# A change to a kernel

A Trainium2 kernel in raw Bass. Each change is traced through the code before it is run; then its result is given, and at the end why.

## The inputs

From the reference program:

~~~python
D_MODEL = 2048
BATCH = 1
SEQ = 256
DEPTH = 1
CHUNK = 64
N_MEM = 256
N_BRANCH = 3
D_CONV = D_MODEL // 2
CONV_WIDTH = 31
ATTN_HEAD_DIM = 64
D_ATTN = D_MODEL // 2
N_ATTN_HEADS = D_ATTN // ATTN_HEAD_DIM
LEFT_CHUNKS = 8
BAND = LEFT_CHUNKS + 1
MAX_REL = 256
N_MEM_HEADS = 4
D_MEM = D_MODEL // 2
MEM_HEAD_DIM = D_MEM // N_MEM_HEADS
D_FF = ((8 * D_MODEL // 3 + 255) // 256) * 256
FFN_CONV_WIDTH = 3
D_IN = 2 * D_CONV + 3 * D_ATTN + D_MEM + N_BRANCH * D_MODEL
SPLITS = (2 * D_CONV, 2 * D_CONV + 3 * D_ATTN, 2 * D_CONV + 3 * D_ATTN + D_MEM)
EPS = 1e-6
NEG_INF = -1e30
HEAD_DIM = 64
N_MIXERS = 4
HEADS_PER_MIXER = 8
GROUP_WIDTH = HEADS_PER_MIXER * HEAD_DIM
MIX_WIDTH = N_MIXERS * GROUP_WIDTH
N_HEADS_TOTAL = N_MIXERS * HEADS_PER_MIXER
SCALE = HEAD_DIM ** -0.5
REL_BUCKETS = 32
REL_MAX_DIST = 2048
DILATED_CONFIGS = ((128, 1), (512, 4), (2048, 16))
SWA_WINDOW = 128
SWA_KV_HEADS = 2
MOBA_BLOCK = 256
MOBA_TOPK = 3
NSA_KV_HEADS = 2
NSA_CMP_BLOCK = 32
def setup_inputs(seed=0):
    out = dict(first_inputs(seed))
    for name, value in second_inputs(seed + 1).items():
        if name != "x":
            out[name + "_2"] = value
    return out
def setup_inputs(seed=0):
    import zlib
    import numpy as np
    out = dict(_drawn_inputs(seed))
    spreads = {}
    factors = {'mem_norm_g': 7.987,
     'gate_b': 2.787,
     'conv_b': 2.804,
     'conv_ln_b': 5.496,
     'rel_bias': 4.691,
     'ffn_conv_b': 2.709,
     'norm1_g_2': 8.0,
     'norm2_g_2': 3.362,
     'nsa_pe_k_2': 8.0,
     'nsa_cmp_w1_k_2': 2.932,
     'nsa_cmp_w2_k_2': 2.779,
     'sinks_2': 64.0,
     'mix_norm_g_2': 8.0,
     'final_g_2': 7.968}
    for name, (base, spread) in spreads.items():
        noise = np.random.default_rng([zlib.crc32(name.encode()), seed]).standard_normal(out[name].shape)
        drawn = base * np.exp(spread * noise) if base else spread * noise
        out[name] = __import__('jax').numpy.asarray(drawn.astype(out[name].dtype))
    for name, factor in factors.items():
        out[name] = (out[name] * factor).astype(out[name].dtype)
    return out
~~~

## The kernel

This version passes the check below. Parts that the changes do not touch are left out, as marked.

~~~python
from contextlib import ExitStack, contextmanager
import numpy as np
import concourse.bass as bass
from concourse import mybir
F32 = mybir.dt.float32
F32R = mybir.dt.float32r
U32 = mybir.dt.uint32
ALU = mybir.AluOpType
ACT = mybir.ActivationFunctionType
AX = mybir.AxisListType
P = 128
S = 256
D = 2048
DC = D // P
HALF = D // 2
HC = HALF // P
# ... lines 17 to 19 left out
FC = DFF // P
G1 = FC // 4
# ... lines 22 to 25 left out
RAW = 4
SPL = 4
AHEAD = SPL - 1
POOLC = 75
SCRATCH = 2048
POOL_AT = SCRATCH + 128
# ... lines 32 to 38 left out
    for _, n, who in PHASES:
# ... lines 40 to 46 left out
BASE = {}
_at = 0
for _name, _n, _ in PHASES:
    BASE[_name] = _at
# ... lines 51 to 92 left out
class Tile:
    def __init__(self, k, i=None, n=0, body=None):
        self.k, self.i, self.n, self.body = k, i, n, k if body is None else body
    def __add__(self, m):
        return Tile(self.k + m, self.i, self.n, self.body)
    def plus(self, value, slope):
        return value if self.i is None else value + slope * self.i
    def count(self):
        return self.plus(self.k + 1, self.n)
    def emptied(self, who):
        if self.i is None:
            return OWN[:max(self.k + 1, 0)].count(who)
        each = OWN[self.body:self.body + self.n].count(who)
        if each == 0:
            return OWN[:self.k + 1 + self.n].count(who)
        return OWN[:self.k + 1 + self.n].count(who) - each + each * self.i
class Tally:
    def __init__(self, sem):
        self.sem, self.n, self.i, self.per = sem, 0, None, 0
# ... lines 112 to 123 left out
def wait(eng, sem, value):
    if not isinstance(value, int) or value > 0:
        eng.wait_ge(sem, value)
# ... lines 127 to 172 left out
    out, at = [], 0
    for kind, _, c in SECOND:
        out.append(at)
        at = at if (kind == "quad" and c < 3) or (kind == "three" and c < 2) else 1 - at
# ... lines 177 to 201 left out
NORMS = [("mem", 16), ("x", 16), ("lnmean", 8), ("lnvar", 8), ("ffn", 16), ("final", 16),
         ("norm1", 16), ("mixb", 4), ("mixd", 4), ("mixa", 4), ("mixc", 4), ("norm2", 16), ("final2", 16)]
NORM_AT = {n: k for k, (n, _) in enumerate(NORMS)}
# ... lines 205 to 212 left out
for _name, _ in NORMS:
# ... lines 214 to 217 left out
SPLITS = [("mem", 16), ("x", 16), ("oa", 8), ("om", 8), ("cv", 8), ("merged", 16), ("ffn", 16),
          ("norm1", 16), ("mixb", 4), ("mixd", 4), ("mixa", 4), ("mixc", 4), ("norm2", 16)]
SPLIT_AT, _at = {}, 0
for _name, _n in SPLITS:
    SPLIT_AT[_name] = (_at, _n)
# ... lines 223 to 230 stand in the diff
          cmpmask_d, tab_d, sinks_d, rbias_d, router_d, gd_d, w2_d, pe_d, grp_d, tri_d, out, fbias_d):
    with ExitStack() as ctx:
# ... lines 233 to 236 left out
        def sem(name):
            return ctx.enter_context(nc.semaphore(name))
        pool = sb("pool", [P, POOLC, S])
        xw_hi = nc.alloc_sbuf_tensor_at("xw_hi", [P, DC, P], F32R, offset=POOL_AT + 16 * 1024)
# ... lines 241 to 246 stand in the diff
        a_both = sb("a_both", [P, 2, DC, S], F32R)
        a_hi, a_lo = a_both[:, 0, :, :], a_both[:, 1, :, :]
        h_hi = sb("h_hi", [P, 4, S], F32R)
        h_lo = sb("h_lo", [P, 4, S], F32R)
# ... lines 251 to 254 left out
        rstd = sb("rstd", [P, S])
        var = sb("var", [P, S])
        mod = sb("mod", [P, 96])
# ... lines 258 to 263 left out
        psT = ps("psT", [P, 2, 1024])
# ... lines 265 to 271 left out
        landed = [sem(f"tile_landed{s}") for s in range(RAW)]
        hi_done, lo_done, used = sem("tile_hi_done"), sem("tile_lo_done"), sem("tile_multiplied")
        emptied = {"A": sem("sums_emptied_act"), "D": sem("sums_emptied_dve")}
        L = {n: sem(f"loaded_{n}") for n in
             ("par", "par_mem", "mem0", "mem1", "mem2", "mem3", "x", "x_again", "ident", "tables", "sinks", "cmp", "gd", "router", "crow")}
        names = ["ones_set", "squares_ready", "sums_part", "variance_ready", "std_ready", "normed_ready",
# ... lines 278 to 286 left out
                 "expert_turned", "expert_down", "group_out", "group_added", "rows_hi", "rows_lo",
# ... lines 288 to 297 stand in the diff
            at, width = PCOL[name]
            if j is None:
                return par[:, at:at + width]
            return par[:, at + j:at + j + n] if isinstance(j, int) else par[:, bass.ds(j + at, n)]
        def chunks(a, n):
            return pool[:, a:a + n, :]
        def flat(a, n):
            return pool[:, a:a + n, :].rearrange("p c s -> p (c s)")
        X, MEMX, KM, VM = 0, 16, 32, 40
        QM, Q, CV = 48, 56, 64
        K, V = 16, 24
        SQ = 64
        SQLN = 48
        WHOLE = 56
# ... lines 312 to 320 stand in the diff
        GELU = 64
# ... lines 322 to 325 left out
        GDRAW, RRAW = 60, 60
# ... lines 327 to 332 stand in the diff
        _cols = [0]
# ... lines 334 to 340 left out
        zero = col(1)
# ... lines 342 to 358 left out
        def _(sp):
            def load_tile(t):
                wait(sp, lo_done, (t + -RAW).count())
                sp.dma_start(raw[:, t.k % RAW, :], tiles[t.k if t.i is None else t.i * t.n + t.k])\
                    .then_inc(landed[t.k % RAW], 16)
# ... lines 364 to 381 left out
            def load_tiles(first, end):
                with sp.Fori(0, (end - first) // 4) as i:
                    for k in range(4):
                        load_tile(Tile(first + k, i, 4))
            def load_piece(k, p):
                sp.dma_start(raw[:, k, 512 * p:512 * p + 512], tiles[k, :, 512 * p:512 * p + 512])\
                    .then_inc(pieces_landed[k][p], 16)
            for g in range(4):
                sp.dma_start(chunks(MEMX + 4 * g, 4), mem_d[:, 4 * g:4 * g + 4, :]).then_inc(L[f"mem{g}"], 16)
                load_piece(0, g)
            for p in range(4):
# ... lines 393 to 399 stand in the diff
                    sp.wait_ge(W["masks_set"], 1)
                for u in local_ticks(n - 6, 0, len(LOCAL_UNITS)) + local_ticks(n - 6, 1, len(LOCAL_UNITS)):
                    load_bias(LOCAL_UNITS, u, 4, SC1)
# ... lines 403 to 429 stand in the diff
                    if u == 0:
                        sp.wait_ge(W["bias_rows_stored"], 16)
                    load_bias(SECOND_UNITS, u, 20, SC2)
            sp.wait_ge(W["group_ids"], 1)
            group = [sp.value_load(idx_big[0:1, 0:1], min_val=0, max_val=3)]
            t = BASE["moe"]
            wait(sp, lo_done, t - RAW + 1)
# ... lines 437 to 443 stand in the diff
                    t = Tile(at + k)
                    if t.k == BASE["moe"]:
                        continue
                    wait(sp, lo_done, (t + -RAW).count())
                    sp.dma_start(raw[:, t.k % RAW, :], tiles[group[s] * 48 + (BASE["moe"] + 12 * j + 4 * part + k)])\
                        .then_inc(landed[t.k % RAW], 16)
# ... lines 450 to 463 left out
        def _(act):
# ... lines 465 to 524 left out
            def last_square(name, c, src, sq):
                if c == 0:
                    act.wait_ge(W["lanes_added"], 3 * RUN.index(name) + 2)
                nc.scalar.activation(pool[:, sq + 4 + c, :], pool[:, src + 12 + c, :], ACT.Square)\
                    .then_inc(W["last_squares"], 1)
            def gain_square(g, c):
                if c == 0 and g > 1:
                    act.wait_ge(W["gain_lanes"], g - 1)
                ins = nc.scalar.activation(pool[:, GAIN_SQ + 4 * (g % 2) + c, :], pool[:, H + 4 * g + c, :], ACT.Square,
                                           scale=pc("final_norm_g", 4 * g + c))
                if g == 3:
                    ins.then_inc(W["gain_last_squares"], 1)
                elif c == 3:
# ... lines 538 to 545 stand in the diff
                for c in range(DC):
                    pair_waits(name, c)
                    nc.scalar.activation(a_hi[:, c, :], pool[:, src + c, :], ACT.Identity, bias=bias[:, c:c + 1])\
                        .then_inc(W["act_hi_ready"], 1)
            def std(name):
                act.wait_ge(W["variance_ready"], NORM_AT[name] + 1)
                nc.scalar.activation(var[:, :], var[:, :], ACT.Sqrt).then_inc(W["std_ready"], 1)
            def hi(name, src, dst, bias=None, pre=None, part=None):
                for c in range(SPLIT_AT[name][1]) if part is None else part:
                    if pre:
                        act.wait_ge(W["normed_ready"], PRE_AT[pre] + c + 1)
                    nc.scalar.activation(a_hi[:, dst + c, :], one(name, src, c), ACT.Identity,
                                         bias=zero if bias is None else bias[:, c:c + 1])\
# ... lines 559 to 587 left out
            def mem_hi(g):
                for c in range(4 * g, 4 * g + 4):
                    nc.scalar.activation(a_hi[:, c, :], pool[:, MEMX + c, :], ACT.Identity, bias=zero,
                                         scale=pc("mem_norm_g", c)).then_inc(W["act_hi_ready"], 1)
# ... lines 592 to 607 left out
            for k in range(HC):
# ... lines 609 to 619 left out
                if k == 4:
                    act.wait_ge(L["x"], 16)
                if 4 <= k < 7:
                    group_squares("x", k - 4, X, SQ)
                if k == 7:
# ... lines 625 to 630 stand in the diff
            hi("x", X, 0, pre="x", part=range(12, 16))
            linear("qm", HC, QM, 1.0 / 16)
# ... lines 633 to 636 left out
            with act.Fori(0, HC // 4) as i:
                for k in range(4):
# ... lines 639 to 641 left out
                    nc.scalar.activation(pool[:, bass.ds(i * 4 + (K + k), 1), :], src, ACT.Identity, bias=zero,
                                         scale=upper_half)
                    nc.scalar.activation(pool[:, bass.ds(i * 4 + (KM + k), 1), :], src, ACT.Identity, bias=zero,
                                         scale=lower_half).then_inc(W["lower_copied"], 1)
# ... lines 646 to 658 left out
            def gate_sigmoid(n):
                t = Tile(BASE["gates"] + n)
                act.wait_ge(emptied["D"], t.emptied("D"))
                nc.scalar.activation(pool[:, gate_slot(n), :], pool[:, gate_slot(n), :], ACT.Sigmoid,
                                     bias=pc("gate_b", n)).then_inc(W["gate_done"], 1)
# ... lines 664 to 697 left out
            for k in range(HC):
                lower_pair("ym", k)
                if k == 1:
                    std("lnvar")
                    for c in range(HC):
                        act.wait_ge(W["normed_ready"], PRE_AT["lnvar"] + c + 1)
                        nc.scalar.activation(cv[:, c, :], cv[:, c, :], ACT.Silu,
                                             bias=pc("ln_b", c)).then_inc(W["cv_silu"], 1)
# ... lines 706 to 714 left out
            for k in range(4, HC):
                act.wait_ge(W["merged_ready"], HC + k + 1)
                if k == 4:
                    act.wait_ge(used, BASE["wo"])
                hi("merged", B1, -8, part=range(2 * k, 2 * k + 2))
            nc.scalar.activation(warm_root, zero, ACT.Sqrt)
            for k in range(DC):
                split(Tile(BASE["wo"] + k) + AHEAD)
                act.wait_ge(emptied["D"], OWN[:BASE["wo"] + k + 1].count("D"))
                if k >= 12:
                    last_square("ffn", k - 12, H, SQ)
                elif k % 4 == 3:
# ... lines 727 to 735 stand in the diff
                nc.scalar.activation(us[:, k, 2:2 + S], psT[:, (t + k).k % 2, S:2 * S], ACT.Copy).then_inc(W["ffn_lower"], 1)
            def up_last_tap(t, k, g, half):
                f = 8 * g + (4 * half + k)
                act.wait_ge(emptied["D"], (t + k).emptied("D"))
                nc.scalar.activation(pool[:, YS + k, :], us[:, k, 2:2 + S], ACT.Identity, scale=pc("fconv_w", 2 * 88 + f),
                                     bias=pc("fconv_b", f)).then_inc(W["ffn_y"], 1)
            def up_silu(k, g, half):
                act.wait_ge(W["taps_done"], 8 * g + (4 * half + k + 1))
                nc.scalar.activation(pool[:, YS + k, :], pool[:, YS + k, :], ACT.Silu).then_inc(W["silu_done"], 1)
            def hidden_hi(t, g):
                act.wait_ge(W["pairs_read"], 4 * g + 6)
                act.wait_ge(used, t.count())
                nc.scalar.activation(h_hi[:, :, :], chunks(HF, 4), ACT.Copy).then_inc(W["hidden_hi"], 1)
            def ffn_groups():
                b = BASE["ffn"]
                for n in range(8):
# ... lines 752 to 758 stand in the diff
                def ffn_group(i, b8, last):
                    for n in range(12):
# ... lines 761 to 763 left out
                        if last and n == 11:
                            act.wait_ge(W["pairs_read"], 4 * G1 + 1)
# ... lines 766 to 788 left out
                for k in range(4):
# ... lines 790 to 800 left out
                    for c in range(4):
                        if c < 3:
                            act.wait_ge(W["tail_chunk"], c + 1)
                        else:
# ... lines 805 to 812 stand in the diff
                .then_inc(W["std_ready"], 1)
# ... lines 814 to 816 left out
            hi_shifted("norm1", PRE, mod[:, 0:16])
# ... lines 818 to 820 left out
            act.wait_ge(L["gd"], 16)
# ... lines 822 to 842 left out
            for n, (kind, dest, x) in enumerate(SECOND):
# ... lines 844 to 870 left out
                elif kind == "rows":
                    act.wait_ge(used, t.count())
                    sums = psT[:, SLOT2[n], 0:S]
                    if dest - K2 in SECOND_KEYS:
                        nc.scalar.activation(pool[:, dest, :], sums, ACT.Identity, bias=zero, scale=upper_half)
                        nc.scalar.activation(pool[:, SECOND_KEYS[dest - K2], :], sums, ACT.Identity, bias=zero,
                                             scale=lower_half).then_inc(emptied["A"], 1)
# ... lines 878 to 888 left out
            for g in range(4):
# ... lines 890 to 892 left out
                for c in range(4 * g, 4 * g + 4):
# ... lines 894 to 899 left out
                    nc.scalar.activation(pool[:, PRE + c, :], pool[:, H + c, :], ACT.Identity, bias=zero,
                                         scale=scale2[:, c:c + 1]).then_inc(W["pre_ready"], 1)
# ... lines 902 to 913 left out
            t = Tile(BASE["moe"])
# ... lines 915 to 921 stand in the diff
                                     ACT.Copy).then_inc(W["expert_hi"] if p < 3 else hi_done, 1)
# ... lines 923 to 1052 left out
        def _(pe):
            def idle_products(n, into=None):
                for _ in range(n):
                    nc.tensor.matmul(psS[:, 1, 0:P] if into is None else into, ones[:, :], ones[:, :],
                                     start=True, stop=True)
            def begin(t):
                pe.wait_ge(lo_done, t.count())
                for who in "AD":
                    wait(pe, emptied[who], (t + -2).emptied(who))
            def three(ps_out, w, x_hi, x_lo, k, first, last):
                slot = w.k % SPL
                wh, wl = w_hi[:, slot, k * P:k * P + P], w_lo[:, slot, k * P:k * P + P]
                nc.tensor.matmul(ps_out, wh, x_hi, start=first, stop=False)
                nc.tensor.matmul(ps_out, wh, x_lo, start=False, stop=False)
                return nc.tensor.matmul(ps_out, wl, x_hi, start=False, stop=last)
            def chunk_split(name, k):
                if name:
                    pe.wait_ge(W["act_lo_ready"], SPLIT_AT[name][0] + k + 1)
# ... lines 1071 to 1080 left out
            def long_product(t, k, at=0):
                dst = psT[:, t.k % 2, 0:2 * S].rearrange("p (h s) -> p h s", h=2)
                nc.tensor.matmul(dst, w_hi[:, t.k % SPL, k * P:k * P + P], a_both[:, :, (k + at) % DC, :],
                                 start=k == 0, stop=False)
# ... lines 1085 to 1093 stand in the diff
                        last = short_product(t, x, at)
                last.then_inc(used, 1)
            def wide_half(t, half, fresh=None, at=0, done=None):
                if half == 0:
                    begin(t)
# ... lines 1099 to 1204 left out
            def run_last(name, c, sq, into=psN):
                pe.wait_ge(W["last_squares"], 4 * RUN.index(name) + c + 1)
                last = nc.tensor.matmul(into, ones[:, :], pool[:, sq + 4 + c, :], start=False,
                                        stop=c == 3 and name not in ("final", "final2"))
                if c == 3 and name != "final2":
                    last.then_inc(W["sums_part"], 3)
# ... lines 1211 to 1236 left out
                                last = nc.tensor.matmul(dst[:, 0:NCMP], q, keys_c[unit["half"]], start=True, stop=True)
# ... lines 1238 to 1352 left out
            with pe.Fori(0, 2) as i:
                for k in range(4):
                    wide_twos(Tile(BASE["wo"] + 4 + k, i, 4), 8)
            for k in range(4):
                wide_twos(Tile(BASE["wo"] + 12 + k), 8)
                if k == 1:
# ... lines 1359 to 1379 stand in the diff
                    for k in range(4):
                        wide_twos(t + k)
# ... lines 1382 to 1807 left out
        def _(dve):
# ... lines 1809 to 1811 left out
            def lo(t):
                if t.i is None and t.k >= NT:
                    return
                dve.wait_ge(hi_done, t.count())
                nc.vector.tensor_tensor(w_lo[:, t.k % SPL, :], raw[:, t.k % RAW, :],
                                        w_hi[:, t.k % SPL, :].bitcast(F32), ALU.subtract).then_inc(lo_done, 1)
# ... lines 1818 to 1825 left out
            def root(name, width, src=psN):
# ... lines 1827 to 1831 left out
                nc.vector.reciprocal(rstd[:, :], var[:, :]).then_inc(W["rstd_ready"], 1)
                dve.wait_ge(W["rstd_ready"], ROOT_AT[name] + 1)
            def root_both():
                dve.wait_ge(W["gain_sums"], 1)
                nc.vector.tensor_scalar(var[:, :], psN, 1.0 / D, EPS, ALU.mult, ALU.add)\
                    .then_inc(W["variance_ready"], 1)
                dve.wait_ge(W["variance_ready"], NORM_AT["final"] + 1)
                nc.vector.scalar_tensor_tensor(pool[:, VAR2, :], var[:, :], EPS * D, psM, ALU.mult, ALU.add)\
                    .then_inc(W["variance_ready"], 1)
# ... lines 1841 to 1854 stand in the diff
                        continue
                    dve.wait_ge(W["act_hi_ready"], SPLIT_AT[name][0] + 2 * p + 2)
                    nc.vector.tensor_tensor(a_lo[:, 2 * p:2 * p + 2, :], chunks(src + 2 * p, 2),
                                            a_hi[:, 2 * p:2 * p + 2, :].bitcast(F32), ALU.subtract)\
                        .then_inc(W["act_lo_ready"], 2)
            def normed(name, src, dst, gain, part=None):
                for c in range(dict(NORMS)[name]) if part is None else part:
                    nc.vector.scalar_tensor_tensor(one(name, dst, c), one(name, src, c), gain[:, c:c + 1],
                                                   rstd[:, :], ALU.mult, ALU.mult).then_inc(W["normed_ready"], 1)
# ... lines 1864 to 1957 left out
                    nc.vector.tensor_copy(pool[:, KM + k, :], psT[:, t.k % 2, 0:S]).then_inc(emptied["D"], 1)
# ... lines 1959 to 1985 left out
                    nc.vector.tensor_copy(rcol, psP[:, 0:2]).then_inc(W["rstd_columns_copied"], 1)
# ... lines 1987 to 1990 left out
            for k in range(1, 4):
                lo(Tile(BASE["vm"] + k) + AHEAD)
                normed("x", X, X, pc("mix_norm_g"), range(6 * k - 6, min(6 * k, DC)))
            for k in range(4):
                lo(Tile(BASE["vm"] + 4 + k) + AHEAD)
                if k:
                    act_lo("x", X, 0, part=range(4 * k - 4, 4 * k))
# ... lines 1998 to 2014 stand in the diff
            with dve.Fori(0, HC // 4) as i:
                for k in range(4):
                    t = Tile(BASE["k"] + k, i, 4)
                    lo(t + AHEAD)
                    dve.wait_ge(W["lower_copied"], i * 4 + (2 * HC + k + 1))
# ... lines 2020 to 2025 left out
            for n in range(2 * HC):
# ... lines 2027 to 2030 left out
                glu = pool[:, GLU + n % 4, :]
                nc.vector.tensor_tensor(glu, psT[:, t.k % 2, 0:S], glu, ALU.add).then_inc(emptied["D"], 1)
# ... lines 2033 to 2063 left out
                    nc.vector.tensor_tensor(gate, psT[:, t.k % 2, 0:S], gate, ALU.add).then_inc(emptied["D"], 1)
# ... lines 2065 to 2075 left out
                    nc.vector.tensor_tensor(whole, halves[:, :, 0, :], whole, ALU.add).then_inc(emptied["D"], 1)
# ... lines 2077 to 2088 left out
            nc.vector.tensor_scalar(rstd[:, :], psN, 1.0 / HALF, None, ALU.mult).then_inc(W["variance_ready"], 1)
# ... lines 2090 to 2101 left out
            for k in range(HC):
                gated("yc", B0, B1, [k])
                if 2 <= k <= 5:
# ... lines 2105 to 2142 stand in the diff
                f = 8 * g + (4 * half + k)
                dve.wait_ge(W["ffn_y"], 8 * g + (4 * half + k + 1))
                y = pool[:, YS + k, :]
                link(nc.vector.scalar_tensor_tensor(y, us[:, k, 1:1 + S], pc("fconv_w", 88 + f), y, ALU.mult, ALU.add))
# ... lines 2147 to 2155 left out
                nc.vector.tensor_tensor(a, psT[:, (t + k).k % 2, :], a, ALU.add).then_inc(emptied["D"], 1)
            def hidden_lo(g):
                dve.wait_ge(W["hidden_hi"], g + 1)
                nc.vector.tensor_tensor(h_lo[:, :, :], chunks(HF, 4), h_hi[:, :, :].bitcast(F32), ALU.subtract)\
                    .then_inc(W["hidden_lo"], 1)
                dve.wait_ge(W["hidden_lo"], g + 1)
# ... lines 2162 to 2179 stand in the diff
                            elif n <= 4:
# ... lines 2181 to 2206 left out
                ffn_group(G1 - 2, Tile(b + 8 + 12 * (G1 - 2)), True)
                up_taps(3, G1 - 1, 1)
                up_pair(3, G1 - 1, 1)
                dve.wait_ge(W["hidden_hi"], G1)
# ... lines 2211 to 2217 stand in the diff
                link(nc.vector.tensor_tensor(gain1[:, :], scale1[:, :], pc("final_norm_g"), ALU.mult))
# ... lines 2219 to 2223 left out
                for k in range(4):
# ... lines 2225 to 2242 left out
                    for g in (2, 3) if k == 3 else (k,):
                        ins = nc.vector.tensor_tensor(chunks(PRE + 4 * g, 4), chunks(H + 4 * g, 4),
                                                      gain1[:, 4 * g:4 * g + 4].unsqueeze(2).to_broadcast([P, 4, S]),
# ... lines 2246 to 2252 stand in the diff
            lo(Tile(BASE["two"] + 2))
            dve.wait_ge(W["gd_hi"], 1)
            hl = h_lo[:, :, :].rearrange("p c s -> p (c s)")
            hh = h_hi[:, :, :].rearrange("p c s -> p (c s)").bitcast(F32)
            nc.vector.tensor_tensor(hl[:, 0:384], flat(GDRAW, 2)[:, 0:384], hh[:, 0:384], ALU.subtract)\
                .then_inc(W["gd_lo"], 1)
            def cmp_in(r):
                wait(dve, W["cmp_lo"], r)
                src = pool[:, V2 + 8 if r else K2 + 9, :]
                into = flat(KP, 2)[:, 0:480].rearrange("p (c n) -> p c n", c=DC)
                for j in range(2):
                    rows = src[64 * j:64 * j + 64, :].rearrange("p (m c q) -> p q c m", c=8, q=2)
# ... lines 2265 to 2280 left out
                nc.vector.tensor_copy(c_x, psT[0:2 * NCMP, SLOT2[n], 0:P]).then_inc(emptied["D"], 1)
# ... lines 2282 to 2618 left out
        def _(pl):
# ... lines 2620 to 2644 left out
            def lanes(name, sq, lane):
                LANES["lanes_added"] = name
                for g in range(3):
                    pl.wait_ge(W["squares_ready"], SQ_AT[name] + g + 1)
                    lane_group(g, sq, lane, "lanes_added")
            pl.dma_start(sinks, sinks_d.partition_broadcast(P)).then_inc(L["sinks"], 16)
            pl.dma_start(rb, rbias_d.partition_broadcast(P)).then_inc(L["sinks"], 16)
            pl.dma_start(grp, grp_d[:, 0:NE]).then_inc(L["sinks"], 16)
            pl.dma_start(iota, grp_d[:, NE:2 * NE]).then_inc(L["sinks"], 16)
# ... lines 2654 to 2659 stand in the diff
                nc.gpsimd.memset(pool[0:64, SC1[2] + 2 * slot, 64:P], NEG)
# ... lines 2661 to 2664 left out
            for c in range(1, HC):
                pl.wait_ge(W["conv_done"], c + 1)
                wait(pl, W["conv_lane"], c - 1)
                nc.gpsimd.tensor_tensor(var[:, :], cv[:, 0, :] if c == 1 else var[:, :], cv[:, c, :], ALU.add)\
                    .then_inc(W["conv_lane"], 1)
            at = SQ_AT["lnvar"]
            for g in range(2):
                pl.wait_ge(W["squares_ready"], at + g + 1)
# ... lines 2673 to 2675 left out
            nc.gpsimd.tensor_tensor(pool[:, SQLN, :], pool[:, SQLN, :], pool[:, SQLN + 4, :], ALU.add)\
# ... lines 2677 to 2686 stand in the diff
            pl.dma_start(flat(Q2 + 3, 2)[0:32, :], maskrow_d).then_inc(L["tables"], 16)
            pl.wait_ge(W["hidden_lo"], G1)
            pl.dma_start(flat(28, 1)[:, 0:64], w2_d[0]).then_inc(L["cmp"], 16)
            pl.dma_start(flat(28, 1)[:, 64:P], w2_d[0]).then_inc(L["cmp"], 16)
            pl.dma_start(flat(28, 1)[:, P:P + 64], w2_d[1]).then_inc(L["cmp"], 16)
            for j in range(2):
                pl.dma_start(flat(29, 1)[64 * j:64 * j + 64, 0:64], pe_d).then_inc(L["cmp"], 16)
# ... lines 2694 to 2762 left out
    ca, cg, q, k, qm, gates = t[0:8], t[8:16], t[16:24], t[24:32], t[40:48], np.concatenate([t[80:96], t[48:80]])
# ... lines 2764 to 2767 left out
    part = [two[:, o[n]:o[n + 1]] for n in range(17)]
# ... lines 2769 to 2793 left out
    out["ada_tiles"] = a["ada_w_2"][0].T.reshape(96, P, 2048)
# ... lines 2795 to 2829 left out
~~~

## The check

Each version is built for the chip and then run in the instruction-level simulator with its race detector on. The run must end, and the outputs must be finite and agree with the reference within bounds. A version can fail by a data race, a semaphore race, a deadlock, NaN or inf, wrong values, a read of memory that it has not written, or a refusal by the build. The simulator fills memory that was never written with NaN and refuses most reads of bytes that still belong to an earlier tile.

## Change 1, to the kernel above

~~~diff
--- before.py
+++ after.py
@@ -223,8 +223,10 @@
     _at += _n
 def split_end(name):
     return sum(SPLIT_AT[name])
-ADA_FIRST = 6
+ADA_HEAD = 13
 ADA_EACH = 9
+ADA_LAST = 2
+ADA_LANDED = [16 * (ADA_HEAD - ADA_HEAD // 2), 16 * (ADA_HEAD // 2), 0]
 def ada_place(k):
     return None if k % 4 == 3 else k - k // 4
 def build(nc, tiles, ada_tiles, x_d, mem_d, params_d, crow_d, rel_rev, onehot_d, maskrow_d, ident_d,
@@ -241,6 +243,8 @@
         xw_lo = nc.alloc_sbuf_tensor_at("xw_lo", [P, DC, P], F32R, offset=POOL_AT + 24 * 1024)
         ident_r = nc.alloc_sbuf_tensor_at("ident_r", [P, P], F32R, offset=POOL_AT + 48 * 1024)
         pt_r = nc.alloc_sbuf_tensor_at("pt_r", [P, 3, S], F32R, offset=POOL_AT + 71 * 1024)
+        u_hi = nc.alloc_sbuf_tensor_at("u_hi", [P, DC, S], F32R, offset=POOL_AT + 16 * 1024)
+        u_lo = nc.alloc_sbuf_tensor_at("u_lo", [P, DC - 4, S], F32R, offset=POOL_AT + 52 * 1024)
         raw = sb("raw", [P, RAW, 2048])
         w_hi = sb("w_hi", [P, SPL, 2048], F32R)
         w_lo = sb("w_lo", [P, SPL, 2048], F32R)
@@ -288,10 +292,10 @@
                  "gate_lower", "gate_whole", "up_lower", "scattered", "scatter_added", "output_stored", "final_ready", "masks_set", "c_act",
                  "mean_sums", "lanes_added", "ffn_lower", "ffn_y", "gates_half", "lower_copied", "lower_pairs", "gated_product", "gate_done", "glu_done", "wo_added", "pool_step", "last_squares", "gain_squares", "gain_lanes",
                  "gain_last_squares", "gain_sums", "rstd_ready", "normed_pairs", "tail_chunk",
-                 "carried", "pre_ready", "rstd_columns", "rstd_columns_copied", "conv_lane", "centred_lane", "first_hi", "first_lo"]
+                 "carried", "pre_ready", "rstd_columns", "rstd_columns_copied", "conv_lane", "centred_lane", "first_hi", "first_lo",
+                 "raw_hi", "raw_lo"]
         W = {n: sem(n) for n in names}
-        pieces_landed = [[sem(f"first_piece{k}_{p}") for p in range(4)] for k in range(2)]
-        expert_piece = [sem(f"expert_piece{p}") for p in range(3)]
+        pieces_landed = [[sem(f"piece{k}_{p}_landed") for p in range(4)] for k in range(2)]
         bias_landed = [sem(f"bias_landed{i}") for i in range(2)]
         ada_landed = [sem(f"ada_landed{i}") for i in range(3)]
         def pc(name, j=None, n=1):
@@ -312,9 +316,10 @@
         GLU = 44
         B0, B1, B2 = 0, 16, 32
         H = 32
-        ADA, CROW = (0, 8, 62), 52
-        US, YS, HF = 20, 25, 48
-        LANE, GAIN_SQ, FINAL_LANE, GAIN_LANE = 72, 62, 70, 71
+        ADA, CROW = (0, 8, 16), 52
+        ADA_EARLY, CROW_EARLY = (24, 64), 16
+        US, YS, HF = 62, 67, 48
+        LANE, GAIN_SQ, FINAL_LANE, GAIN_LANE = 72, 16, 71, 74
         VAR2, RSTD2 = 16, 17
         PRE = 0
         KP, SQM, GSIG, RSIG = 30, 24, 62, 63
@@ -327,6 +332,8 @@
         slots = flat(CV, 11)[:, 0:(HC + 1) * (S + PAD)].rearrange("p (c s) -> p c s", c=HC + 1)
         hp = slots[:, 1:HC + 1, :]
         cv = slots[:, 0:HC, 0:S]
+        def raw_low(c):
+            return u_lo[:, c, :] if c < DC - 4 else h_lo[:, c - (DC - 4), :]
         def one(name, src, c):
             return cv[:, c, :] if name in ("cv", "lnvar") else pool[:, src + c, :]
         us = flat(US, 5)[:, 0:4 * (S + 2)].rearrange("p (c s) -> p c s", c=4)
@@ -393,7 +400,19 @@
                 load_piece(1, p)
             for k in range(2, 4):
                 load_tile(Tile(k))
-            load_tiles(4, BASE["glu"] + 4)
+            load_tiles(4, 16)
+            for n in range(16, 32):
+                load_tile(Tile(n))
+                j = n - 16
+                if j == 0:
+                    sp.wait_ge(W["act_lo_ready"], split_end("mem"))
+                    sp.wait_ge(W["last_squares"], 4)
+                if j == 1:
+                    sp.wait_ge(W["variance_ready"], NORM_AT["x"] + 1)
+                if j < ADA_HEAD:
+                    wait(sp, W["ada_done"], j - 1)
+                    sp.dma_start(flat(ADA_EARLY[j % 2], 8), ada_tiles[j]).then_inc(ada_landed[j % 2], 16)
+            load_tiles(32, BASE["glu"] + 4)
             for n in range(4, 24):
                 load_tile(Tile(BASE["glu"] + n))
                 if n == 6:
@@ -403,27 +422,26 @@
             load_tiles(BASE["gates"] + 8, BASE["ffn"] + 4)
             def load_ada(j, slot, i=None):
                 if i is None:
-                    wait(sp, W["ada_done"], j - 2)
+                    sp.wait_ge(W["ada_done"], ADA_HEAD + j - 2)
                 else:
-                    sp.wait_ge(W["ada_done"], i * ADA_EACH + (j - 2))
-                sp.dma_start(flat(ADA[slot], 8), ada_tiles[j if i is None else i * ADA_EACH + j])\
+                    sp.wait_ge(W["ada_done"], i * ADA_EACH + (ADA_HEAD + j - 2))
+                sp.dma_start(flat(ADA[slot], 8), ada_tiles[ADA_HEAD + j if i is None else i * ADA_EACH + (ADA_HEAD + j)])\
                     .then_inc(ada_landed[slot], 16)
-            sp.wait_ge(W["act_lo_ready"], split_end("ffn"))
             f0 = BASE["ffn"]
             for f in range(4, 12):
                 load_tile(Tile(f0 + f))
-                load_ada(f - 4, (f - 4) % 3)
-            def ffn_loads(t, i, end):
+                if f == 8:
+                    sp.wait_ge(W["act_lo_ready"], split_end("ffn"))
+                if f > 9:
+                    load_ada(f - 10, f - 10)
+            with sp.Fori(0, G1 - 2) as i:
                 for k in range(12):
-                    load_tile(t + k)
+                    load_tile(Tile(f0 + 12 + k, i, 12))
                     if ada_place(k) is not None:
-                        n = ada_place(k)
-                        if end is None or 8 + n + ADA_EACH * end < 96:
-                            j = 8 + n + (0 if end is None else ADA_EACH * end)
-                            load_ada(j, j % 3, i)
-            with sp.Fori(0, G1 - 2) as i:
-                ffn_loads(Tile(f0 + 12, i, 12), i, None)
-            ffn_loads(Tile(f0 + 12 * (G1 - 1)), None, G1 - 2)
+                        j = ADA_LAST + ada_place(k)
+                        load_ada(j, j % 3, i)
+            for k in range(12):
+                load_tile(Tile(f0 + 12 * (G1 - 1) + k))
             for n in range(len(SECOND)):
                 load_tile(Tile(BASE["two"] + n))
                 for u in ticks_at(n - 6, 0, N_UNITS) + ticks_at(n - 6, 1, N_UNITS):
@@ -437,7 +455,7 @@
             for p in range(4):
                 sp.dma_start(raw[:, t % RAW, 512 * p:512 * p + 512],
                              tiles[group[0] * 48 + t][:, 512 * p:512 * p + 512])\
-                    .then_inc(expert_piece[p] if p < 3 else landed[t % RAW], 16)
+                    .then_inc(pieces_landed[0][p] if p < 3 else landed[t % RAW], 16)
             def load_expert(at, e, part):
                 s, j = EXPERTS[e]
                 for k in range(4):
@@ -538,8 +556,8 @@
                     ins.then_inc(W["gain_squares"], 1)
             def pair_waits(name, c):
                 act.wait_ge(W["normed_pairs"], 8 * FAST.index(name) + c // 2 + 1)
-            def hi_pairs(name, src):
-                for c in range(0, DC, 2):
+            def hi_pairs(name, src, part):
+                for c in part:
                     pair_waits(name, c)
                     nc.scalar.activation(a_hi[:, c:c + 2, :], chunks(src + c, 2), ACT.Copy).then_inc(W["act_hi_ready"], 2)
             def hi_shifted(name, src, bias):
@@ -625,6 +643,8 @@
                     for c in range(4):
                         last_square("x", c, X, SQ)
             std("x")
+            act.wait_ge(L["crow"], 16)
+            nc.scalar.activation(flat(CROW_EARLY, 8), flat(CROW_EARLY, 8), ACT.Silu).then_inc(W["c_act"], 1)
             act.wait_ge(W["rstd_columns_copied"], 1)
             token_major("vm", VM, then=("x", X), scale=rcol)
             act.wait_ge(used, BASE["qm"])
@@ -727,9 +747,11 @@
                     group_squares("ffn", k // 4, H, SQ)
                 nc.scalar.activation(pool[:, PRE + k, :], pool[:, H + k, :], ACT.Identity, bias=zero,
                                      scale=pc("ffn_norm_g", k)).then_inc(W["pre_ready"], 1)
+                if k == 0:
+                    act.wait_ge(W["act_lo_ready"], split_end("merged"))
+                nc.scalar.activation(u_hi[:, k, :], pool[:, H + k, :], ACT.Identity, bias=zero,
+                                     scale=pc("ffn_norm_g", k)).then_inc(W["raw_hi"], 1)
             std("ffn")
-            act.wait_ge(used, BASE["ffn"])
-            hi_pairs("ffn", PRE)
             def up_lower(t, k, g, half):
                 act.wait_ge(W["pairs_read"], 4 * g + (2 * half + k // 2 + 1))
                 act.wait_ge(used, (t + k).count())
@@ -752,7 +774,15 @@
                     half, k = n // 4, n % 4
                     t = Tile(b + 4 * half)
                     split(t + k + AHEAD)
-                    up_lower(t, k, 0, half)
+                    if n == 0:
+                        act.wait_ge(used, BASE["ffn"])
+                    if n < 4:
+                        hi_pairs("ffn", PRE, (4 * n, 4 * n + 2))
+                    else:
+                        up_lower(t, k, 0, half)
+                    if n == 7:
+                        act.wait_ge(L["crow"], 32)
+                        nc.scalar.activation(flat(CROW, 8), flat(CROW, 8), ACT.Silu).then_inc(W["c_act"], 1)
                     if n in (2, 4, 6):
                         up_silu((n - 1) % 4, 0, (n - 1) // 4)
                     up_last_tap(t, k, 0, half)
@@ -805,8 +835,6 @@
                             act.wait_ge(emptied["D"], OWN[:b + 12 * G1].count("D"))
                         last_square("final", c, H, US)
                         gain_square(3, c)
-            act.wait_ge(L["crow"], 16)
-            nc.scalar.activation(flat(CROW, 8), flat(CROW, 8), ACT.Silu).then_inc(W["c_act"], 1)
             ffn_groups()
             act.wait_ge(W["variance_ready"], NORM_AT["norm1"] + 1)
             nc.scalar.activation(pool[:, VAR2, :], pool[:, VAR2, :], ACT.Sqrt, bias=zero, scale=1.0 / D)\
@@ -915,7 +943,7 @@
             wait(act, used, (t + -SPL).count())
             for p in range(4):
                 if p < 3:
-                    act.wait_ge(expert_piece[p], 16)
+                    act.wait_ge(pieces_landed[0][p], 32)
                 else:
                     act.wait_ge(landed[t.k % RAW], 16 * (t.k // RAW + (t.k % RAW > 1)))
                 nc.scalar.activation(w_hi[:, t.k % SPL, 512 * p:512 * p + 512], raw[:, t.k % RAW, 512 * p:512 * p + 512],
@@ -1085,9 +1113,10 @@
             def short_product(t, k, at=0):
                 return nc.tensor.matmul(psT[:, t.k % 2, 0:S], w_lo[:, t.k % SPL, k * P:k * P + P],
                                         a_hi[:, (k + at) % DC, :], start=False, stop=k == DC - 1)
-            def wide_twos(t, at=0):
+            def wide_twos(t, at=0, fresh=None):
                 begin(t)
                 for k in range(0, DC, 2):
+                    chunk_split(fresh, k + 1)
                     for x in (k, k + 1):
                         long_product(t, x, at)
                     for x in (k, k + 1):
@@ -1359,21 +1388,20 @@
                     run_lane("ffn", LANE)
                 if k:
                     run_last("ffn", k - 1, SQ)
-            run_last("ffn", 3, SQ)
-            idle_products(14)
             def ffn_groups():
                 b = BASE["ffn"]
-                begin(Tile(b))
-                begin(Tile(b + 1))
-                for k in range(DC):
-                    chunk_split("ffn", k)
-                    for m in range(2):
-                        long_product(Tile(b + m), k)
-                    for m in range(2):
-                        last = short_product(Tile(b + m), k)
-                        if k == DC - 1:
-                            last.then_inc(used, 1)
-                for k in range(2, 8):
+                for m in range(4):
+                    t = Tile(b + m)
+                    begin(t)
+                    for k in range(DC):
+                        if m == 0:
+                            pe.wait_ge(W["raw_lo"], k + 1)
+                        last = three(psT[:, t.k % 2, 0:S], t, u_hi[:, k, :], raw_low(k), k, k == 0, k == DC - 1)
+                        if m == 0 and k == 6:
+                            run_last("ffn", 3, SQ)
+                    last.then_inc(used, 1)
+                wide_twos(Tile(b + 4), fresh="ffn")
+                for k in range(5, 8):
                     wide_twos(Tile(b + k))
                 with pe.Fori(0, G1 - 1) as i:
                     t = Tile(b + 8, i, 12)
@@ -1841,14 +1869,14 @@
                 dve.wait_ge(W["std_ready"], NORM_AT["final"])
                 nc.vector.reciprocal(pool[:, RSTD2, :], pool[:, VAR2, :]).then_inc(W["rstd_ready"], 1)
                 dve.wait_ge(W["rstd_ready"], ROOT_AT["norm1"] + 1)
-            def by_pairs(name, src, rows, bias=None):
+            def by_pairs(name, src, rows, bias=None, part=range(8)):
                 def scaled(p):
                     pair = chunks(src + 2 * p, 2)
                     nc.vector.tensor_tensor(pair, pair, rows.unsqueeze(1).to_broadcast([P, 2, S]), ALU.mult)\
                         .then_inc(W["normed_pairs"], 1)
-                scaled(0)
-                for p in range(8):
-                    if p < 7:
+                scaled(part[0])
+                for p in part:
+                    if p < part[-1]:
                         scaled(p + 1)
                     if bias is not None:
                         act_lo(name, src, 0, bias=bias, part=range(2 * p, 2 * p + 2))
@@ -1998,17 +2026,24 @@
             act_lo("x", X, 0, part=range(12, 16))
             def join(src, dst, scale):
                 nc.vector.scalar_tensor_tensor(dst, src, scale, dst, ALU.mult, ALU.add).then_inc(emptied["D"], 1)
-            def joined(name, at, dest, scale):
-                with dve.Fori(0, HC // 4) as i:
-                    for k in range(4):
-                        t = Tile(BASE[name] + k, i, 4)
-                        lo(t + AHEAD)
-                        dve.wait_ge(W["lower_copied"], i * 4 + (at + k + 1))
-                        join(psT[:, t.k % 2, 0:S], pool[:, bass.ds(i * 4 + (dest + k), 1), :], scale)
-            joined("qm", 0, QM, 1.0 / 16)
+            def early_ada(j):
+                dve.wait_ge(ada_landed[j % 2], 16 * (j // 2 + 1))
+                buf = flat(ADA_EARLY[j % 2], 8)
+                nc.vector.tensor_tensor_reduce(out=buf, in0=buf, in1=flat(CROW_EARLY, 8), scale=1.0, scalar=0.0,
+                                               op0=ALU.mult, op1=ALU.add, accum_out=mod[:, j:j + 1])\
+                    .then_inc(W["ada_done"], 1)
+            dve.wait_ge(W["c_act"], 1)
+            for n in range(HC):
+                t = Tile(BASE["qm"] + n)
+                lo(t + AHEAD)
+                dve.wait_ge(W["lower_copied"], n + 1)
+                join(psT[:, t.k % 2, 0:S], pool[:, QM + n, :], 1.0 / 16)
+                early_ada(n)
             for n in range(HC):
                 t = Tile(BASE["q"] + n)
                 lo(t + AHEAD)
+                if n < ADA_HEAD - HC:
+                    early_ada(HC + n)
                 dve.wait_ge(W["lower_copied"], HC + n + 1)
                 join(psT[:, t.k % 2, 0:S], pool[:, Q + n, :], 1.0 / 8)
                 attend(MEM_UNITS, 0, SC1, QM, mem_ticks(n, 1, 8))
@@ -2105,38 +2140,41 @@
                     act_lo("merged", B1, 8, part=range(2 * k - 4, 2 * k - 2))
             act_lo("merged", B1, -8, part=range(8, DC))
             dve.wait_ge(L["x_again"], 16)
-            with dve.Fori(0, DC // 4) as i:
-                for k in range(4):
-                    t = Tile(BASE["wo"] + k, i, 4)
-                    dve.wait_ge(used, t.count())
-                    h = pool[:, bass.ds(4 * i + (H + k), 1), :]
-                    nc.vector.tensor_tensor(h, psT[:, t.k % 2, S:2 * S], h, ALU.add).then_inc(W["wo_added"], 1)
-                    dve.wait_ge(W["wo_added"], i * 4 + (k + 1))
-                    nc.vector.tensor_tensor(h, psT[:, t.k % 2, 0:S], h, ALU.add).then_inc(emptied["D"], 1)
+            for k in range(DC):
+                t = Tile(BASE["wo"] + k)
+                dve.wait_ge(used, t.count())
+                h = pool[:, H + k, :]
+                nc.vector.tensor_tensor(h, psT[:, t.k % 2, S:2 * S], h, ALU.add).then_inc(W["wo_added"], 1)
+                dve.wait_ge(W["wo_added"], k + 1)
+                nc.vector.tensor_tensor(h, psT[:, t.k % 2, 0:S], h, ALU.add).then_inc(emptied["D"], 1)
+                if k < DC - 1:
                     lo(t + AHEAD)
+                dve.wait_ge(W["raw_hi"], k + 1)
+                nc.vector.scalar_tensor_tensor(raw_low(k), h, pc("ffn_norm_g", k), u_hi[:, k, :].bitcast(F32),
+                                               ALU.mult, ALU.subtract).then_inc(W["raw_lo"], 1)
+            lo(Tile(BASE["ffn"] + 2))
             dve.wait_ge(emptied["D"], OWN[:BASE["ffn"]].count("D"))
             root("ffn", D)
             dve.wait_ge(W["pre_ready"], 16)
-            by_pairs("ffn", PRE, rstd[:, :])
             nc.vector.memset(us[:, :, 0:2], 0.0).then_inc(W["pairs_read"], 2)
-            def ada_dot(n, i=None):
+            def ada_dot(n, i):
                 slot = n % 3
-                if i is None:
-                    dve.wait_ge(ada_landed[slot], 16 * (n // 3 + 1))
-                else:
-                    dve.wait_ge(ada_landed[slot], i * (16 * ADA_EACH // 3) + 16 * ((ADA_FIRST + n) // 3 + 1))
+                dve.wait_ge(ada_landed[slot], i * (16 * ADA_EACH // 3) + (ADA_LANDED[slot] + 16 * (n // 3 + 1)))
                 buf = flat(ADA[slot], 8)
                 nc.vector.tensor_tensor_reduce(out=buf, in0=buf, in1=flat(CROW, 8), scale=1.0, scalar=0.0,
                                                op0=ALU.mult, op1=ALU.add, accum_out=ada_acc[:, n:n + 1])\
                     .then_inc(W["ada_done"], 1)
-            def ada_keep(n, i=None):
-                dve.wait_ge(W["ada_done"], n if i is None else i * ADA_EACH + (ADA_FIRST + n))
-                dst = mod[:, 0:n] if i is None else \
-                    mod[:, i * ADA_EACH + ADA_FIRST:i * ADA_EACH + ADA_FIRST + n] if isinstance(i, int) else \
-                    mod[:, bass.ds(i * ADA_EACH + ADA_FIRST, n)]
+            def ada_keep(n, i):
+                dve.wait_ge(W["ada_done"], i * ADA_EACH + (ADA_HEAD + n))
+                at = i * ADA_EACH + ADA_HEAD
+                dst = mod[:, at:at + n] if isinstance(i, int) else mod[:, bass.ds(at, n)]
                 link(nc.vector.tensor_copy(dst, ada_acc[:, 0:n]))
+            def up_scaled(t, k):
+                dve.wait_ge(used, (t + k).count())
+                nc.vector.tensor_tensor(us[:, k, 2:2 + S], psT[:, (t + k).k % 2, 0:S], rstd[:, :], ALU.mult)\
+                    .then_inc(emptied["D"], 1)
             def up_add(t, k, g, half):
-                dve.wait_ge(W["ffn_lower"], 8 * g + (4 * half + k + 1))
+                dve.wait_ge(W["ffn_lower"], 8 * g + (4 * half + k - 3))
                 u = us[:, k, 2:2 + S]
                 nc.vector.tensor_tensor(u, psT[:, (t + k).k % 2, 0:S], u, ALU.add).then_inc(emptied["D"], 1)
             def up_taps(k, g, half):
@@ -2162,18 +2200,21 @@
             def ffn_groups():
                 b = BASE["ffn"]
                 for n in range(8):
-                    if n >= 8 - ADA_FIRST:
-                        ada_dot(n - (8 - ADA_FIRST))
+                    if n < 4:
+                        by_pairs("ffn", PRE, rstd[:, :], part=range(2 * n, 2 * n + 2))
                     if n:
                         up_taps((n - 1) % 4, 0, (n - 1) // 4)
                     if n in (3, 5, 7):
                         up_pair((n - 2) % 4, 0, (n - 2) // 4)
                     lo(Tile(b + n) + AHEAD)
-                    up_add(Tile(b + 4 * (n // 4)), n % 4, 0, n // 4)
-                ada_keep(ADA_FIRST)
+                    if n < 4:
+                        up_scaled(Tile(b), n)
+                    else:
+                        up_add(Tile(b + 4), n % 4, 0, 1)
+                dve.wait_ge(W["c_act"], 2)
                 def ffn_group(i, t, last):
                         for n in range(12):
-                            if ada_place(n) is not None:
+                            if ada_place(n) is not None and (not last or ada_place(n) < ADA_LAST):
                                 ada_dot(ada_place(n), i)
                             if n == 0:
                                 up_taps(3, i, 1)
@@ -2211,7 +2252,7 @@
                 nc.vector.tensor_tensor(h_lo[:, 3, :], pool[:, HF + 3, :], h_hi[:, 3, :].bitcast(F32), ALU.subtract)\
                     .then_inc(W["hidden_lo"], 1)
                 lo(Tile(b + 12 * G1 - 5) + AHEAD)
-                ada_keep(ADA_EACH, G1 - 2)
+                ada_keep(ADA_LAST, G1 - 2)
                 link(nc.vector.tensor_tensor(mod[:, :], mod[:, :], pc("ada_b"), ALU.add))
                 nc.vector.scalar_tensor_tensor(scale1[:, :], mod[:, 16:32], 1.0, pc("norm1_g"), ALU.add, ALU.mult)
                 link(nc.vector.scalar_tensor_tensor(scale2[:, :], mod[:, 64:80], 1.0, pc("norm2_g"), ALU.add, ALU.mult))
@@ -2246,7 +2287,6 @@
                                                       ALU.mult)
                 link(ins)
                 lo(Tile(b + 12 * G1 - 2) + AHEAD)
-            dve.wait_ge(W["c_act"], 1)
             ffn_groups()
             root_both()
             by_pairs("norm1", PRE, pool[:, RSTD2, :], bias=mod[:, 0:16])
@@ -2654,6 +2694,9 @@
             pl.dma_start(cm_add, cmpmask_d[:, 0:2 * NCMP]).then_inc(L["sinks"], 16)
             pl.dma_start(cm_mul, cmpmask_d[:, 2 * NCMP:4 * NCMP]).then_inc(L["sinks"], 16)
             lanes("mem", SQ, LANE)
+            pl.wait_ge(W["act_lo_ready"], split_end("mem"))
+            pl.wait_ge(W["last_squares"], 4)
+            pl.dma_start(flat(CROW_EARLY, 8), crow_d.partition_broadcast(P)).then_inc(L["crow"], 16)
             lanes("x", SQ, LANE)
             pl.wait_ge(W["act_lo_ready"], split_end("x"))
             for slot in range(2):
@@ -2677,10 +2720,10 @@
                 .then_inc(W["centred_lane"], 1)
             pl.wait_ge(W["merged_ready"], HC)
             pl.dma_start(chunks(H, DC), x_d).then_inc(L["x_again"], 16)
-            pl.wait_ge(W["act_lo_ready"], split_end("merged"))
+            lanes("ffn", SQ, LANE)
+            pl.wait_ge(used, BASE["ffn"] + 4)
             pl.dma_start(flat(GDRAW, 2)[:, 0:384], gd_d).then_inc(L["gd"], 16)
             pl.dma_start(flat(CROW, 8), crow_d.partition_broadcast(P)).then_inc(L["crow"], 16)
-            lanes("ffn", SQ, LANE)
             pl.wait_ge(W["ada_done"], 96)
             pl.dma_start(flat(Q2, 1)[0:32, 0:32], tab_d).then_inc(L["tables"], 16)
             pl.dma_start(flat(Q2 + 1, 2)[0:32, :], onehot_d).then_inc(L["tables"], 16)
~~~

### Trace

1. Hunks, in order.
- Constants: `ADA_HEAD=13`, `ADA_LAST=2`, `ADA_LANDED=[112, 96, 0]`.
- Aliases: `u_hi` at pool slot 16 (16 chunks) and `u_lo` at slot 52 (12 chunks), one slot being 1 KiB.
- Semaphores `raw_hi`, `raw_lo`; `expert_piece` becomes reused `pieces_landed[0]`.
- Placement: `ADA=(0,8,16)`, `ADA_EARLY=(24,64)`, `CROW_EARLY=16`, `US,YS=62,67`, `GAIN_SQ=16`, `GAIN_LANE=74`; `raw_low` is new.
- SP: 13 early ada loads between tiles 16 and 31; later loads renumbered.
- ACT: early `Silu` of crow; `u_hi` written during wo; `hi_pairs` split in parts; second `Silu` at n=7.
- PE: `run_last("ffn", 3)` moves inside tile b; tiles b..b+3 multiply `u_hi`/`raw_low`; b+4 uses `fresh="ffn"`.
- DVE: `early_ada`, unrolled wo loop writing `raw_low`, `up_scaled`, changed ada counts.
- Pool: early crow load, `lanes("ffn")` earlier, gd and crow loads behind `used`.

2. Ada totals. D_FF is (8*2048//3 + 255)//256*256 = 5632, taking `DFF` as that, so FC=44 and G1=11. Early 13, head 2, loop 9*9=81: the sum is 96. Early loads go 7 to parity 0 and 6 to parity 1, giving 112 and 96. First `ada_dot(0, 0)` waits slot 0 at 0+112+16=128, the eighth load there. `ada_dot(2, 0)` waits slot 2 at 16, its first load. The last call, i=9, n=1: 9*48+96+16=544 on slot 1. Loads there: 6 early, plus late j in 0..82 with j%3=1, which is 28, so 34*16=544. The counts match.

3. Early ada buffers. Are slots 24..31 free at j=0? They held MEMX; SP waits `act_lo_ready` at `split_end("mem")`, so both readers forming the split are past. Slots 64..71 held x squares; j=1 waits `variance_ready` for x, which follows the PE sums. CROW_EARLY 16..23 is the K area; `early_ada(12)` runs at q n=4, before the `emptied` increments for q n=4, and the k phase's products wait on those through `begin`. The values of SC1 are not printed, so the meeting of `attend(MEM_UNITS, 0, SC1, ...)` with odd early loads cannot be judged.

4. Double-buffer order: load j waits `ada_done` at j-1, while buffer j%2 was last read by dot j-2, the (j-1)th increment. That closes reuse. The late load j=0 waits 11 and sits in slots 0..7, the PRE area; `split_end("ffn")` was awaited at f=8, so PRE has been consumed.

5. Crow. `L["crow"]` reaches 16 by the first DMA. The second DMA waits `used` at BASE ffn+4, which depends on far later work, so the first wait for 16 can meet only one DMA. The second crow goes to slots 52..59, where u_lo chunks 0..7 lay; `used` +4 means tiles b..b+3 are complete. GDRAW 60,61 is covered by the same wait. These two are guarded.

6. Expert pieces. `pieces_landed[0][p]` gets 16 at tile 0 and 16 at the moe tile; ACT waits 32. The moe DMA follows `wait(sp, lo_done, t - RAW + 1)`, so the earlier wait for 16 is long past. No ambiguity.

7. wo writes. `u_hi[:, k, :]` falls in slots 16..31, formerly merged B1; ACT waits `act_lo_ready` at `split_end("merged")` for k=0, so both ACT and DVE reads are over. DVE writes `raw_low(k)` after `raw_hi` k+1: k=0 slot 52, k=9 slot 61, k=10 slot 62, k=11 slot 63, k=12..15 in h_lo. The tensor operand, the pointer scalar and the F32 view sit in SBUF. `lo` of wo+17 is issued at k=14; k=15 is skipped and `lo(Tile(BASE["ffn"] + 2))` stands in for it.

8. New `US`. `us = flat(US, 5)[:, 0:4 * (S + 2)]` starts at slot 62, and us row c begins at element 258c. Row 0 covers slot 62 wholly and elements 0,1 of slot 63. Row 1 begins at slot 63 element 2. Rows 2 and 3 lie in slots 64..66. Thus us rows 0 and 1 share bytes with u_lo chunks 10 and 11. Is every PE read of those chunks over before us is written?

9. PE order in tile b: k=0..6, then `run_last("ffn", 3, SQ)`, whose last product does `last.then_inc(W["sums_part"], 3)`; then k=7..15. At k=10 it reads `raw_low(10)`, slot 62. Tiles b+1, b+2, b+3 read it again.
DVE order: `root("ffn", D)`, which needs the sums; `wait_ge(W["pre_ready"], 16)`, an ACT signal; then `nc.vector.memset(us[:, :, 0:2], 0.0)`. The sums are ready after k=6 of tile b at the earliest. The only printed PE signal later than that is `used`, incremented after k=15. No printed wait on `used` for tile b precedes the memset. Could the hidden body of `root` hold one? It serves other norms too and is called here with only a name and width; a wait there likely concerns the sums. Even a wait for tile b would leave b+1.

10. The next writer is stronger evidence. `up_scaled(Tile(b), 0)` waits `used` at the count of tile b only, then writes `us[:, 0, 2:2+S]`: element 2 of slot 62 through element 1 of slot 63. Tile b+1 needs `begin`, and `emptied` for tile (b+1)-2 = b-1 only, so it may start before this write and reads chunk 10 at its k=10. Neither direction is ordered. For tile b+2, `begin` waits `emptied` of tile b, so on a chip it certainly reads the scaled u instead of the low part: a finite but large error in chunk 10. `up_scaled(1)` spoils chunk 11 likewise. No view closes this: `u_lo` has offset `POOL_AT + 52 * 1024` with 12 chunks, and only the last four go to h_lo. The pool's base is taken as POOL_AT, as the other aliases use it.

11. Remaining places. Squares: us rows 2 and 3 reach slots 64..66 of SQ; root's sums follow the PE read of lanes and last squares, so the memset there is ordered. PE progress: tile b needs raw_lo 16, given by the wo loop without any ffn dependency; b+3 needs `lo(b+3)`, issued at n=0 after `by_pairs`, which needs ACT's `hi_pairs`, which waits `used` at BASE ffn only. No cycle. `ffn_lower` index: n=4 gives 1, and DVE waits 8*0+4+0-3=1. ADA slot 2, 16..23, lands after `ada_done` 13, past u_hi's readers: SP reaches it beyond f=8's `split_end("ffn")` wait and `load_tile(f0+12)`, whose `lo_done` of f0+8 needs w slot reuse behind tile b+4.

12. Weighing. The counts, the moved loads and the semaphore reuse hold. The decisive fault is the overlap of us rows 0 and 1 with u_lo chunks 10 and 11, first met as a DVE memset unordered with PE reads of `raw_low(10)` and `raw_low(11)`. Wrong values would follow on a chip in tiles b+2 and b+3, but in the check the race detector is expected to stop earlier. The forecast is a data race in SBUF.

Verdict before the run: it fails with a data race (chance of passing: 4 in 100).

### Result

The version deadlocked.

~~~text
DeadlockException: Deadlock detected!
simulate(): machine quiescent with 65 timeline(s) still parked — deadlock:
  core 0 I-131: parked on SemWait { wait: SyncWait { sync_type: semaphore, id: 153, ant_name: Some("ada_done"), wait_mode: sem_ge_imm, wait_value: Some(1), wait_reg: None }, receive_overhead_ns: 0 }
  core 0 I-18551: parked on SemWait { wait: SyncWait { sync_type: semaphore, id: 104, ant_name: Some("tile_hi_done"), wait_mode: sem_ge_imm, wait_value: Some(20), wait_reg: None }, receive_overhead_ns: 7 }
  core 0 I-22810: parked on SemWait { wait: SyncWait { sync_type: semaphore, id: 135, ant_name: Some("recip_ready"), wait_mode: sem_ge_imm, wait_value: Some(1), wait_reg: None }, receive_overhead_ns: 35 }
[cut]
~~~

## Trying a fix

The cut message parks one waiter at `ada_done` 1 and another at `tile_hi_done` 20. The first is SP's `wait(sp, W["ada_done"], j - 1)` for j=2, after tile 18. The second is likely DVE's `lo(t + AHEAD)` for tile 19, at qm n=0 if `BASE["qm"]` is 16. It needs tile 19, which SP issues only after its wait, while `early_ada(0)` stands behind that `lo`. `recip_ready` is likely downstream. `early_ada(j-2)` follows `lo` of tile 17+j in both phases, so load j must follow tile 17+j; `j = n - 16` is one early. Shifting SP's index mends the q loop too. Step 10's overlap of `us` with `u_lo` chunks 10 and 11 remains behind; `u_lo` moves to slots 50..61, whose `HF` part is likely written only after `up_scaled(3)`.

~~~diff
--- before.py
+++ after.py
@@ -245,5 +245,5 @@
         pt_r = nc.alloc_sbuf_tensor_at("pt_r", [P, 3, S], F32R, offset=POOL_AT + 71 * 1024)
         u_hi = nc.alloc_sbuf_tensor_at("u_hi", [P, DC, S], F32R, offset=POOL_AT + 16 * 1024)
-        u_lo = nc.alloc_sbuf_tensor_at("u_lo", [P, DC - 4, S], F32R, offset=POOL_AT + 52 * 1024)
+        u_lo = nc.alloc_sbuf_tensor_at("u_lo", [P, DC - 4, S], F32R, offset=POOL_AT + 50 * 1024)
         raw = sb("raw", [P, RAW, 2048])
         w_hi = sb("w_hi", [P, SPL, 2048], F32R)
@@ -404,5 +404,5 @@
             for n in range(16, 32):
                 load_tile(Tile(n))
-                j = n - 16
+                j = n - 17
                 if j == 0:
                     sp.wait_ge(W["act_lo_ready"], split_end("mem"))
@@ -410,5 +410,5 @@
                 if j == 1:
                     sp.wait_ge(W["variance_ready"], NORM_AT["x"] + 1)
-                if j < ADA_HEAD:
+                if 0 <= j < ADA_HEAD:
                     wait(sp, W["ada_done"], j - 1)
                     sp.dma_start(flat(ADA_EARLY[j % 2], 8), ada_tiles[j]).then_inc(ada_landed[j % 2], 16)
~~~

Load j now follows tile 17+j, the last tile that `early_ada(j-2)` needs, so the cycle is gone; j=12 falls at n=29, inside the loop, and the totals stay 7 and 6. Slots 50..61 clear `us` at 62. The risks are the unprinted `SC1` slots against odd early loads in 64..71, the unprinted use of slots 50 and 51 before wo, and the unprinted `HF` order in `up_pair`. These leave the outcome open, somewhat favourable. Chance of passing: 60 in 100.

The patched version passed the check.

The run confirms that the shifted loads end the deadlock; the patched version was not run on a chip. The shift cures it: each early load, with the waits in front of it, now stands one tile later in SP's stream. The value 16 for `BASE["qm"]` rests on left-out lines; the parked count of 20, which is that of tile 16 + `AHEAD`, fits it. The move of `u_lo` was not tested alone, so no run shows that it was needed; only the printed code does. Its use of slots 50 and 51, which belong to `HF`, guessed at left-out lines of `up_pair` and of earlier phases; the check reported no conflict there.

## Why change 1 failed

The code's order decides the case: in one in-order stream a wait must not stand ahead of the load that its increment needs. Before the change, `load_tiles(4, BASE["glu"] + 4)` issued these tiles with no wait on `ada_done` between them. A chip would hang too; the Trainium skill's page on debugging hangs lists unsatisfiable semaphore waits as a cause.

The overlap of step 10 has its own rule, read from the code and not shown by a run: bytes may be reused only after their last reader, here tile b+3, and `up_scaled(0)` waits for tile b alone.

The trace in hindsight. Step 4 quoted the `ada_done` wait at j-1 and checked only that it protects the buffer. It assumed that the increment could arrive. Step 11 then declared "No cycle" after tracing only the ffn phase. No step ran the early loop by hand on SP and DVE together, which shows the cycle before any run.

The race of steps 8 to 10 is a separate, later fault by the printed code. The failing run stopped before it, so neither run showed it. The patched version lacks that overlap, because `u_lo` ends at slot 61 and `us` starts at slot 62. Step 12 ranked this race first, though a certain deadlock in an earlier phase is met before it. Its statement that the moved loads hold is false: the early ada loads placed between tiles 16 and 31 make the cycle.

To carry over. When a wait for buffer reuse is inserted into an in-order load stream, check progress as well as reuse: find what the awaited increment's engine waits for anywhere before it, including tiles fetched AHEAD and what other engines must do first, and confirm that every load of this stream among them is issued before the wait.
